# A change to a kernel

A Trainium2 kernel in raw Bass. Each change is traced through the code before it is run; then its result is given, and at the end why.

## The inputs

From the reference program:

~~~python
D_MODEL = 1024
BATCH = 1
SEQ = 512
DEPTH = 2
GDN_HEADS = 8
GDN_HEAD_DIM = 128
GDN_WIDTH = GDN_HEADS * GDN_HEAD_DIM
CONV_K = 4
GDN_CHUNK = 64
DSA_HEADS = 8
DSA_HEAD_DIM = 128
DSA_WIDTH = DSA_HEADS * DSA_HEAD_DIM
IDX_HEADS = 8
IDX_HEAD_DIM = 64
TOPK_MAX = 256
DSA_QBLK = 64
ROPE_THETA = 10000.0
FF_DIM = -(-8 * D_MODEL // (3 * 256)) * 256
NORM_EPS = 1e-6
IN_SIZES = (
    3 * GDN_WIDTH,
    GDN_WIDTH,
    GDN_HEADS,
    GDN_HEADS,
    3 * DSA_WIDTH,
    IDX_HEADS * IDX_HEAD_DIM,
    IDX_HEAD_DIM,
    IDX_HEADS,
    D_MODEL,
    D_MODEL,
)
IN_COLS = 3 * GDN_WIDTH + GDN_WIDTH + 2 * GDN_HEADS + 3 * DSA_WIDTH + IDX_HEADS * IDX_HEAD_DIM + IDX_HEAD_DIM + IDX_HEADS + 2 * D_MODEL
kernel_name = "hybrid_gdn_dsa_gated_block"
_drawn_inputs = setup_inputs
def setup_inputs(seed: int = 0) -> dict:
    key = jax.random.key(seed)
    ks = jax.random.split(key, 15)
    f32 = jnp.float32
    def normal(k, shape, scale):
        return jax.random.normal(k, shape, f32) * scale
    def gain(k, shape):
        return 1.0 + 0.02 * jax.random.normal(k, shape, f32)
    x = normal(ks[0], (BATCH, SEQ, D_MODEL), 1.0)
    norm_mix = gain(ks[1], (DEPTH, D_MODEL))
    w_in = normal(ks[2], (DEPTH, D_MODEL, IN_COLS), D_MODEL ** -0.5)
    conv_w = normal(ks[3], (DEPTH, CONV_K, 3 * GDN_WIDTH), CONV_K ** -0.5)
    a_log = jnp.log(jax.random.uniform(ks[4], (DEPTH, GDN_HEADS), f32, minval=1.0, maxval=16.0))
    dt = jnp.exp(jax.random.uniform(ks[5], (DEPTH, GDN_HEADS), f32, minval=math.log(1e-3), maxval=math.log(1e-1)))
    dt_bias = dt + jnp.log(-jnp.expm1(-dt))
    gdn_norm = gain(ks[6], (DEPTH, GDN_HEAD_DIM))
    w_out_gdn = normal(ks[7], (DEPTH, GDN_WIDTH, D_MODEL), GDN_WIDTH ** -0.5)
    w_out_dsa = normal(ks[8], (DEPTH, DSA_WIDTH, D_MODEL), DSA_WIDTH ** -0.5)
    w_o = normal(ks[9], (DEPTH, D_MODEL, D_MODEL), D_MODEL ** -0.5)
    norm_ffn = gain(ks[10], (DEPTH, D_MODEL))
    w_gate_up = normal(ks[11], (DEPTH, D_MODEL, 2 * FF_DIM), D_MODEL ** -0.5)
    w_down = normal(ks[12], (DEPTH, FF_DIM, D_MODEL), FF_DIM ** -0.5)
    norm_final = gain(ks[13], (D_MODEL,))
    return {"x": x, "norm_mix": norm_mix, "w_in": w_in, "conv_w": conv_w, "a_log": a_log,
            "dt_bias": dt_bias, "gdn_norm": gdn_norm, "w_out_gdn": w_out_gdn, "w_out_dsa": w_out_dsa,
            "w_o": w_o, "norm_ffn": norm_ffn, "w_gate_up": w_gate_up, "w_down": w_down,
            "norm_final": norm_final}
def setup_inputs(seed=0):
    import zlib
    import numpy as np
    out = dict(_drawn_inputs(seed))
    spreads = {}
    factors = {'gdn_norm': 4.998, 'norm_final': 7.504, 'norm_ffn': 3.983}
    for name, (base, spread) in spreads.items():
        noise = np.random.default_rng([zlib.crc32(name.encode()), seed]).standard_normal(out[name].shape)
        drawn = base * np.exp(spread * noise) if base else spread * noise
        out[name] = __import__('jax').numpy.asarray(drawn.astype(out[name].dtype))
    for name, factor in factors.items():
        out[name] = (out[name] * factor).astype(out[name].dtype)
    return out
~~~

## The kernel

This version passes the check below. Parts that the changes do not touch are left out, as marked.

~~~python
from contextlib import ExitStack
import numpy as np
import concourse.bass as bass
from concourse import mybir
P = 128
F32 = mybir.dt.float32
F32R = mybir.dt.float32r
ALU = mybir.AluOpType
ACT = mybir.ActivationFunctionType
DEPTH, SEQ, D = 2, 512, 1024
KD = D // P
NH, HD = 8, 128
NC = SEQ // P
# ... lines 14 to 38 left out
HALF = KD // 2
HALVES = 2 * TILES * DEPTH
RING = 6
# ... lines 42 to 49 left out
LEVELS = [1, 2, 4, 8, 16, 32, 64]
TOP = LEVELS[-1]
FIRST = 3
SB = LEVELS[FIRST]
NB = P // SB
M_ID, M_ONE, M_INCL, M_STRICT, M_CNEG, M_BLOCK, M_ROW, M_LEVEL = 0, 1, 2, 3, 4, 5, 6, 7
# ... lines 56 to 60 left out
        self.sem, self.names = sem, names
        self.start = len(names) + 1
        self.at = {n: self.start + i + 1 for i, n in enumerate(names)}
        assert len(self.at) == len(names)
        self.cursor = 0
    def after(self, turn, name):
        return turn * len(self.names) + self.at[name]
    def done(self, turns):
        return turns * len(self.names) + self.start
    def step(self, name):
        assert self.names[self.cursor % len(self.names)] == name, (name, self.names[self.cursor % len(self.names)])
        self.cursor += 1
        return self.sem
def hybrid_trunk(nc, x_t, w_tiles, vecs_in, mats_in, rope_in, out_t):
    with ExitStack() as ctx:
# ... lines 76 to 78 left out
        def sb(name, shape, dt=F32, at=None):
            size = int(np.prod(shape)) * 4
            if at is None:
                at = place[0]
                place[0] += -(-size // 32) * 32
            return nc.alloc_sbuf_tensor_at(name, [P, *shape], dt, offset=at)
        ROW = SEQ * 4
# ... lines 86 to 120 left out
        ident, ones = mats[:, M_ID, :], mats[:, M_ONE, :]
# ... lines 122 to 131 left out
        nxt = slot(10) + 64
        conv_acc = [sb(f"conv_acc{j}", [SEQ], at=nxt + j * ROW) for j in range(2)]
        conv_tanh = [sb(f"conv_tanh{j}", [SEQ], at=nxt + (2 + j) * ROW) for j in range(2)]
        nxt += 4 * ROW
        def per_head(name, k, shape=(NC, P)):
            return [sb(f"{name}{s}", list(shape), at=nxt + (k * 2 + s) * ROW) for s in range(2)]
        q_f = per_head("q_f", 0)
        k_f = per_head("k_f", 1)
        v_f = per_head("v_f", 2)
        z_raw = per_head("z_raw", 3)
        z_act = per_head("z_act", 4)
        sq_q = per_head("sq_q", 5)
        decay = per_head("decay", 5)
        k_b = per_head("k_b", 6)
        k_sq = per_head("k_sq", 7)
        decay_s = per_head("decay_s", 7)
        mt = [per_head("mt_even", 8), per_head("mt_odd", 7)]
        w_t = per_head("w_t", 8)
        k_bg = per_head("k_bg", 9)
# ... lines 151 to 160 stand in the diff
        a_t = per_head("a_t", 16)
        qk_t = per_head("qk_t", 17)
        front0 = slot(8) + 64
        dx0, dxs, dx1, dxt, rq, rk = (sb(n, [SEQ], at=front0 + j * ROW)
                                      for j, n in enumerate(("dx0", "dxs", "dx1", "dxt", "rq", "rk")))
        dv = sb("dv", [SEQ], at=slot(52))
        d_tanh = sb("d_tanh", [SEQ], at=slot(53))
        sg0 = slot(14) + 64
        ob0 = sg0 + KD * ROW
        rest0 = ob0 + NH * ROW
# ... lines 171 to 173 left out
        s_m = [sb(f"s_m{j}", [SEQ], at=rest0 + (1 + j) * ROW) for j in range(NC)]
        p_t = [sb(f"p_t{j}", [NC, P], at=rest0 + (1 + NC + j) * ROW) for j in range(NC)]
# ... lines 176 to 182 left out
        m_g = [sb(f"m_g{j}", [SEQ], at=front0 + (2 + j) * ROW) for j in range(2)]
        m_m = [sb(f"m_m{j}", [SEQ], at=front0 + (4 + j) * ROW) for j in range(2)]
# ... lines 185 to 190 left out
        bank = [ctx.enter_context(nc.psum_tensor(f"bank{b}", [P, SEQ], F32)) for b in range(8)]
        dense = bank[:2]
        bx = [bank[2], bank[5]]
        by = [bank[3], bank[6]]
        bz = [bank[4], bank[7]]
        def chunks(t):
            return t[:, :].rearrange("p (c t) -> p c t", c=NC)
        def over_free(col):
# ... lines 199 to 204 stand in the diff
        s_rope = sem_of("rope_landed")
        s_x = [sem_of(f"x_landed{k}") for k in range(KD // 2)]
        s_out = sem_of("output_stored")
        landed = [sem_of(f"w_landed{i}") for i in range(RING)]
# ... lines 209 to 213 left out
        def steps(name, names):
            made = Steps(sem_of(name), names)
            every_step[name.rsplit("_", 1)[1]].append(made)
            return made
# ... lines 218 to 223 stand in the diff
            return [f"{n}{s}" for n in names for s in range(2)]
        def two_of(*names):
            return [f"{n}{j}" for j in range(2) for n in names]
# ... lines 227 to 231 left out
        rms_p = steps("rms_pe", ["ss", "bc"])
        nrm_a = steps("ffnnorm_act", [n for m in ks for n in (f"hi{m}", f"sq{m}")] + ["sqrt"])
        nrm_v = steps("ffnnorm_dve", ["lo0", "lo1"] + [n for m in range(2, KD) for n in (f"sum{m - 1}", f"lo{m}")] + ["var", "rstd", "scale"])
        nrm_p = steps("ffnnorm_pe", ["ss", "bc"])
# ... lines 236 to 240 left out
                      + ["w_col", "ab_col", "xa", "nxa", "abs", "u", "d", "m", "den", "rden", "lnm", "lny", "log1p",
                         "relu", "soft", "g", "b1", "beta", "total", "gam", "togo"]
                      + [f"acc{t}_{i}" for t, i in IR] + [f"mask{t}" for t in TOPK_TILES])
        idx_p = steps("idx_pe", ["w_tr", "cum"] + [f"lg{t}_{i}" for t, i in IR])
# ... lines 245 to 258 stand in the diff
        top_v = steps("topk_dve", [m for r in range(ROUNDS) for m in
                                   [f"max{r}_{t}" for t in TOPK_TILES] + [f"held{r}"] + [f"take{r}_{t}" for t in TOPK_TILES]])
        bias_v = steps("bias_dve", [f"bias{t}" for t in TOPK_TILES])
        dsa_fa = steps("dsafront_act", ["xq", "xsq", "xk", "xsk", "xv", "ga"])
        dsa_fv = steps("dsafront_dve", ["cq", "snq", "q", "ck", "snk", "k", "ga"])
        dsa_p = steps("dsa_pe", ["vt"] + [f"S{t}" for t in qt4] + [m for t in qt4 for m in (f"T{t}", f"O{t}")])
        dsa_v = steps("dsa_dve", ["go0", "m0", "n0", "go1", "m1", "n1", "go2", "m2", "n2", "i0", "p0", "go3", "m3", "n3", "i1", "p1", "i2", "p2", "i3", "p3"])
        dsa_a = steps("dsa_act", ["vt"] + [f"e{t}" for t in qt4] + [f"T{t}" for t in qt4] + ["o"])
# ... lines 267 to 273 left out
        dn_p = steps("down_pe", [f"m{m}" for m in ks if m % HALF < HALF - 1])
        dn_v = steps("down_dve", [f"h{m}" for m in ks])
        fin_v = steps("final_dve", [f"y{k}" for k in ks])
# ... lines 277 to 284 stand in the diff
                weight = FILL_WEIGHT[tiles]
                total = sum(weight.get(n, 1) for n in SPOTS)
                upto = [round(tiles * 3 * KD * sum(weight.get(n, 1) for n in SPOTS[:i + 1]) / total) for i in range(len(SPOTS))]
                self.products = {n: b - a for n, a, b in zip(SPOTS, [0, *upto], upto)}
# ... lines 289 to 291 left out
                if tiles == len(FR):
                    spot = {1: ("kk", "kk", "qk", "sub", "T0_")}
# ... lines 294 to 315 left out
        def _(pool):
            start_counts(pool, "pool")
            made = [0]
            def w_lo_through(u):
                while made[0] <= min(u, HALVES - 1):
                    j = made[0] % RING
                    pool.wait_ge(s_hi, made[0] + 1)
                    nc.gpsimd.tensor_tensor(w_lo[j][:], w_raw[j][:], w_hi[j][:].bitcast(F32), ALU.subtract).then_inc(s_lo, 1)
# ... lines 324 to 326 left out
            def gdn(l, i, first, tiles):
                t = l * PAIRS + i
                plan = Plan(tiles)
                def stages(*names):
                    for n in names:
                        for m in plan.ends[n]:
                            w_lo_after(l, first + m)
                def mask(L):
                    for s in range(2):
                        if L == FIRST:
                            pool.wait_ge(gdn_v.sem, gdn_v.after(t, f"at{s}"))
# ... lines 338 to 344 stand in the diff
                    pool.wait_ge(gdn_a.sem, gdn_a.after(t, f"exp{s}"))
                    nc.gpsimd.tensor_tensor(decay_s[s][:], decay[s][:], mat4(M_STRICT), ALU.mult).then_inc(gdn_g.step(f"ds{s}"), 1)
                stages("vt")
                for s in range(2):
                    pool.wait_ge(gdn_v.sem, gdn_v.after(t, f"at{s}"))
                    by_block = "p c (g i) -> p c g i"
                    nc.gpsimd.tensor_tensor(mt[0][s][:].rearrange("p c (i g) -> p c g i", i=SB), a_t[s][:].rearrange(by_block, i=SB),
                                            mat4(M_BLOCK).rearrange(by_block, i=SB), ALU.mult).then_inc(gdn_g.step(f"dg{s}"), 1)
                stages("kbT", "kk", "qk")
                mask(FIRST)
                for s in range(2):
                    pool.wait_ge(gdn_a.sem, gdn_a.after(t, f"eg{s}"))
                    nc.gpsimd.tensor_tensor(q_d[s][:], q_d[s][:], q_f[s][:], ALU.mult).then_inc(gdn_g.step(f"qd{s}"), 1)
                stages("sub", "T0_")
                mask(FIRST + 1)
# ... lines 360 to 366 stand in the diff
                            nc.gpsimd.tensor_tensor(qk_t[s][:], qk_t[s][:], mat4(M_INCL), ALU.mult).then_inc(gdn_g.step(f"qm{s}"), 1)
                    if L == FIRST + 1:
# ... lines 369 to 376 stand in the diff
                    pool.wait_ge(rms_a.sem, rms_a.after(turn, f"hi{k}"))
                    nc.gpsimd.tensor_tensor(xn_lo[:, k, :], sq[:, k, :], xn_hi[:, k, :].bitcast(F32), ALU.subtract).then_inc(rms_g.step(f"lo{k}"), 1)
            w_lo_through(0)
# ... lines 380 to 387 left out
        def _(act):
# ... lines 389 to 400 left out
            def copy(dst, src, scale=1.0):
                return nc.scalar.activation(dst, src, ACT.Copy, scale=scale)
# ... lines 403 to 407 left out
            def rms_hi(turn):
                for k in ks:
                    act.wait_ge(rms_v.sem, rms_v.after(turn, f"y{k}"))
                    copy(xn_hi[:, k, :], sq[:, k, :]).then_inc(rms_a.step(f"hi{k}"), 1)
# ... lines 412 to 416 left out
            def index(l):
                for j in range(5):
# ... lines 419 to 422 left out
                    copy(ix0[j % 2][:], dense[j % 2][:]).then_inc(idx_a.step(f"x{j}"), 1)
                    swap(ixs[j % 2], dense[j % 2], IHD // 2, P if j < 4 else IHD).then_inc(idx_a.step(f"xs{j}"), 1)
                act.wait_ge(idx_v.sem, idx_v.after(l, "r4"))
                copy(ik[IHD:, :], ik[:IHD, :]).then_inc(idx_a.step("k2"), 1)
# ... lines 427 to 453 left out
            def front(l, i, m, during, split_next=True):
# ... lines 455 to 466 left out
                else:
# ... lines 468 to 473 left out
                    copy(conv_acc[b][:], dense[j][:], scale=tap).then_inc(front_a.step(f"tap{m}"), 1)
# ... lines 475 to 479 left out
            def gdn(l, i, tiles, tile_of):
                t = l * PAIRS + i
                plan = Plan(tiles)
                def stages(*names):
                    for n in names:
                        for m, what in plan.steps[n]:
                            if what == "tanh":
                                front_tanh(l, i + 1, m)
                        for m in plan.ends[n]:
                            tile_of(m)
                for s in range(2):
                    act.wait_ge(front_a.sem, front_a.after(t, f"raw{3 + 4 * s}"))
                    act.wait_ge(gdn_v.sem, gdn_v.done(t))
                    nc.scalar.activation(z_act[s][:], z_raw[s][:], ACT.Tanh, scale=0.5).then_inc(gdn_a.step(f"ztanh{s}"), 1)
                for s in range(2):
                    act.wait_ge(front_v.sem, front_v.after(t, f"silu{4 * s + 2}"))
                    nc.scalar.activation(sq_q[s][:], q_f[s][:], ACT.Square).then_inc(gdn_a.step(f"sqq{s}"), 1)
                for s in range(2):
                    act.wait_ge(gdn_p.sem, gdn_p.after(t, f"kt{s}"))
                    for c in range(NC):
                        last = nc.scalar.activation(k_sq[s][:, c, :], chunks(bx[s])[:, c, :], ACT.Square, accum_out=rinv[:, s, 1, c:c + 1])
                    last.then_inc(gdn_a.step(f"sqk{s}"), 1)
                act.wait_ge(gdn_v.sem, gdn_v.after(t, "vark"))
                nc.scalar.activation(rinv[:, :, 1, :], rinv[:, :, 1, :], ACT.Sqrt).then_inc(gdn_a.step("sqrtk"), 1)
                stages("kt", "gb")
                act.wait_ge(gdn_v.sem, gdn_v.after(t, "varq1"))
                nc.scalar.activation(rinv[:, :, 0, :], rinv[:, :, 0, :], ACT.Sqrt).then_inc(gdn_a.step("sqrtq"), 1)
                stages("ss")
                for s in range(2):
                    act.wait_ge(gdn_v.sem, gdn_v.after(t, f"ga{s}"))
                    nc.scalar.activation(decay[s][:], decay[s][:], ACT.Exp).then_inc(gdn_a.step(f"exp{s}"), 1)
                stages("vt")
                def evac(name, dst, src, scale=1.0):
                    for s in range(2):
                        act.wait_ge(gdn_p.sem, gdn_p.after(t, f"{name}{s}"))
                        rows = src[s] if len(src[s].shape) == 3 else chunks(src[s])
                        copy(dst[s][:], rows, scale=scale).then_inc(gdn_a.step(f"{name}{s}"), 1)
                    stages(name)
                evac("kbT", kbT, bx)
                for s in range(2):
# ... lines 520 to 532 stand in the diff
                stages(*STAGES[STAGES.index("V0_"):STAGES.index("oss")])
                for s in range(2):
                    act.wait_ge(gdn_p.sem, gdn_p.after(t, f"O{NC - 1}_{s}"))
                    nc.scalar.activation(o_sq[s][:], chunks(bz[s]), ACT.Square).then_inc(gdn_a.step(f"osq{s}"), 1)
                for s in range(2):
                    copy(o_s[s][:], chunks(bz[s])).then_inc(gdn_a.step(f"o{s}"), 1)
                stages("oss")
                act.wait_ge(gdn_v.sem, gdn_v.after(t, "ovar"))
                nc.scalar.activation(ocol[:], ocol[:], ACT.Sqrt).then_inc(gdn_a.step("osqrt"), 1)
                stages("obc")
            def dsa_front(l, hd, m, between=None):
# ... lines 544 to 547 left out
                if m < 2:
# ... lines 549 to 551 left out
                    copy(x0[:], dense[j][:]).then_inc(dsa_fa.step(f"x{n}"), 1)
                    swap(xs, dense[j], HD // 2, P).then_inc(dsa_fa.step(f"xs{n}"), 1)
                elif m == 2:
                    if hd > 0:
                        act.wait_ge(dsa_p.sem, dsa_p.after(t - 1, "vt"))
                    copy(dv[:], dense[j][:]).then_inc(dsa_fa.step("xv"), 1)
# ... lines 558 to 563 left out
            def dsa(l, hd, ahead):
                t = l * NH + hd
                act.wait_ge(dsa_p.sem, dsa_p.after(t, "vt"))
                copy(v_tok[:], chunks(bank[2])).then_inc(dsa_a.step("vt"), 1)
# ... lines 568 to 578 left out
                for q in qt4:
                    act.wait_ge(dsa_p.sem, dsa_p.after(t, f"T{q}"))
                    copy(p_t[q][:, :q + 1, :], chunks(bank[3 + q])[:, :q + 1, :]).then_inc(dsa_a.step(f"T{q}"), 1)
# ... lines 582 to 584 left out
                copy(o_b[:, hd, :], bank[7][:]).then_inc(dsa_a.step("o"), 1)
# ... lines 586 to 681 left out
        def _(dve):
            start_counts(dve, "dve")
            V = nc.vector
            def tile_done(l, n):
                dve.wait_ge(s_tile, 2 * (l * TILES + n + 1))
            def tt_(out, a, b, op):
                return V.tensor_tensor(out, a, b, op)
# ... lines 689 to 696 left out
                dve.wait_ge(rms_p.sem, rms_p.after(turn, "ss"))
# ... lines 698 to 715 left out
            def index(l):
# ... lines 717 to 773 left out
                for u, (t, i) in enumerate(IR):
# ... lines 775 to 779 left out
                    if i == 0:
                        ins = V.tensor_scalar(left[t][:], irl[u % 2][:, :n], w_col[:, t, 0:1], None, ALU.mult)
                    else:
                        ins = stt(left[t][:], irl[u % 2][:, :n], w_col[:, t, i:i + 1], left[t][:], ALU.mult, ALU.add)
# ... lines 784 to 826 left out
            def gdn(l, i, tiles, tile_of):
# ... lines 828 to 831 left out
                def stages(*names):
                    for n in names:
                        for m, what in plan.steps[n]:
                            if what != "tanh":
                                front(l, i + 1, m, what, True)
                        if tile_of:
                            for m in plan.ends[n]:
                                tile_of(m)
                        if n in topk_at:
                            topk(t, *topk_at[n])
# ... lines 842 to 865 left out
                for s in range(2):
                    dve.wait_ge(gdn_p.sem, gdn_p.after(t, f"gb{s}"))
# ... lines 868 to 871 left out
                for s in range(2):
                    dve.wait_ge(gdn_p.sem, gdn_p.after(t, f"vt{s}"))
                    stt(v_b[s][:], chunks(bz[s]), 0.5, over_free(hcol[:, s, 0, :]), ALU.mult, ALU.mult).then_inc(gdn_v.step(f"vb{s}"), 1)
                dve.wait_ge(gdn_a.sem, gdn_a.after(t, "sqrtq"))
# ... lines 876 to 881 left out
                for s in range(2):
                    dve.wait_ge(gdn_p.sem, gdn_p.after(t, f"kk{s}"))
                    dve.wait_ge(gdn_g.sem, gdn_g.after(t, f"ds{s}"))
# ... lines 885 to 890 left out
                whole, step_col = in_blocks(bank[7][:, :2 * NC * SB]), in_blocks(bank[7][:, 2 * NC * SB:4 * NC * SB])
                V.tensor_copy(inv[:], rows_of_block).then_inc(gdn_v.step("inv0"), 1)
                for s in range(2):
                    dve.wait_ge(gdn_g.sem, gdn_g.after(t, f"dg{s}"))
# ... lines 895 to 901 left out
                for s in range(2):
                    dve.wait_ge(gdn_p.sem, gdn_p.after(t, f"qk{s}"))
                    for c in range(NC):
                        last = stt(qk_t[s][:, c, :], chunks(bx[s])[:, c, :], rinv[:, s, 1, c:c + 1], decay[s][:, c, :], ALU.mult, ALU.mult)
                    last.then_inc(gdn_v.step(f"qk{s}"), 1)
                upper = bank[4][:].rearrange("p (sc j i) -> p sc j i", j=SB, i=SB)
                dve.wait_ge(gdn_p.sem, gdn_p.after(t, "sub"))
                for j in range(SB - 1):
                    n = SB - 1 - j
                    dve.wait_ge(gdn_v.sem, gdn_v.after(t, f"inv{j}"))
                    tt_(step_col[:, :, :n], inv[:, :, j:j + 1].to_broadcast([P, 2 * NC, n]), upper[:, :, j, j + 1:], ALU.mult).then_inc(gdn_v.step(f"col{j}"), 1)
                    dve.wait_ge(gdn_v.sem, gdn_v.after(t, f"col{j}"))
                    tt_(inv[:, :, j + 1:], inv[:, :, j + 1:], step_col[:, :, :n], ALU.subtract).then_inc(gdn_v.step(f"inv{j + 1}"), 1)
                dve.wait_ge(gdn_v.sem, gdn_v.after(t, f"inv{SB - 1}"))
                V.tensor_copy(whole, inv[:]).then_inc(gdn_v.step("whole"), 1)
                dve.wait_ge(gdn_v.sem, gdn_v.after(t, "whole"))
                for s in range(2):
                    spots = [P, NC, NB, SB]
# ... lines 920 to 934 stand in the diff
                        dve.wait_ge(gdn_p.sem, gdn_p.after(t, f"V{c}_{s}"))
                        V.tensor_copy(v_new[s][:], chunks(bx[s])[:, c, :]).then_inc(gdn_v.step(f"V{c}_{s}"), 1)
                    stages(f"V{c}_")
                    if c < NC - 1:
                        for s in range(2):
                            dve.wait_ge(gdn_p.sem, gdn_p.after(t, f"S{c}_{s}"))
                            src = chunks(by[s])[:, c, :]
                            if c == 0:
                                ins = V.tensor_copy(state[s][0][:], src)
                            else:
                                ins = stt(state[s][c % 2][:], state[s][(c - 1) % 2][:], htotal[:, s, c:c + 1], src, ALU.mult, ALU.add)
                            ins.then_inc(gdn_v.step(f"S{c}_{s}"), 1)
                        stages(f"S{c}_")
                    stages(f"O{c}_")
                for s in range(2):
                    dve.wait_ge(gdn_p.sem, gdn_p.after(t, f"oss{s}"))
                    tt_(ocol[:, s, :], bx[s][:, :NC], fq[:, 1, s, :], ALU.mult).then_inc(gdn_v.step(f"ox{s}"), 1)
# ... lines 952 to 954 left out
                dve.wait_ge(gdn_a.sem, gdn_a.after(t, "osqrt"))
                V.reciprocal(ocol[:], ocol[:]).then_inc(gdn_v.step("orinv"), 1)
                dve.wait_ge(gdn_v.sem, gdn_v.after(t, "orinv"))
                tt_(ocol[:], ocol[:], fq[:, 0], ALU.mult).then_inc(gdn_v.step("orf"), 1)
                for s in range(2):
                    dve.wait_ge(gdn_p.sem, gdn_p.after(t, f"obc{s}"))
                    stt(o_s[s][:], o_s[s][:], vec[:, V_GDN:V_GDN + 1], chunks(by[s]), ALU.mult, ALU.mult).then_inc(gdn_v.step(f"ou{s}"), 1)
# ... lines 962 to 1029 left out
            for l in range(DEPTH):
# ... lines 1031 to 1067 left out
                dve.wait_ge(nrm_p.sem, nrm_p.after(l, "ss"))
# ... lines 1069 to 1074 left out
                for i in range(KF // 2):
                    t = l * (KF // 2) + i
                    for j in range(2):
                        one = 2 * i + j
# ... lines 1079 to 1103 left out
        def _(pe):
            start_counts(pe, "pe")
            def mm(out, lhsT, rhs, start=True, stop=True):
                return nc.tensor.matmul(out, lhsT, rhs, start=start, stop=stop)
            class Dense:
# ... lines 1109 to 1115 left out
                def issue(self, count):
                    for n in range(self.n, min(self.n + count, self.products)):
                        m, k, p = n // (3 * KD), n // 3 % KD, n % 3
                        u = 2 * (self.l * TILES + self.first + m) + k // HALF
                        if k == 0 and p == 0:
                            self.bank_free(m)
                        if k % HALF == 0 and p == 0:
                            pe.wait_ge(s_lo, u + 1)
                        if p != 1:
                            self.x_ready(m, k, p == 2)
                        w = w_lo if p == 1 else w_hi
                        hi, lo = self.x(m)
                        ins = mm(self.banks[m % len(self.banks)][:], w[u % RING][:, k % HALF, :], (lo if p == 2 else hi)[:, k, :],
                                 start=(k == 0 and p == 0), stop=(k == KD - 1 and p == 2))
                        if k % HALF == HALF - 1 and p == 2:
                            ins.then_inc(s_tile, 1)
                    self.n += count
# ... lines 1133 to 1156 left out
            def columns(dst, src):
                for c in range(NC):
                    last = nc.tensor.transpose(chunks(dst)[:, c, :], src[:, c, :], ident)
                return last
            def per_chunk(dst, lhsT, rhs):
                for c in range(NC):
                    last = mm(chunks(dst)[:, c, :], lhsT[:, c, :], rhs[:, c, :])
                return last
# ... lines 1165 to 1205 left out
            def dsa_front(l, hd):
                def bank_free(m):
                    t = l * NH + hd
                    if m >= 2:
                        pe.wait_ge(dsa_fa.sem, dsa_fa.after(t, f"xs{'qk'[m - 2]}"))
# ... lines 1211 to 1217 left out
            def gdn(l, i, d, tiles):
                t = l * PAIRS + i
                dense_after = Plan(tiles).products
                d.issue(dense_after["start"])
                for s in range(2):
# ... lines 1223 to 1226 left out
                    columns(bx[s], k_f[s]).then_inc(gdn_p.step(f"kt{s}"), 1)
                d.issue(dense_after["kt"])
                for s in range(2):
                    if s == 0:
                        pe.wait_ge(gdn_v.sem, gdn_v.after(t, "hcol"))
                    spread(by[s], hcol[:, s, 3, :]).then_inc(gdn_p.step(f"gb{s}"), 1)
                d.issue(dense_after["gb"])
                for s in range(2):
                    pe.wait_ge(gdn_a.sem, gdn_a.after(t, f"sqq{s}"))
                    for c in range(NC):
                        last = mm(bz[s][:, c:c + 1], sq_q[s][:, c, :], ones[:, 0:1])
                    last.then_inc(gdn_p.step(f"ss{s}"), 1)
                d.issue(dense_after["ss"])
                for s in range(2):
                    pe.wait_ge(front_v.sem, front_v.after(t, f"silu{4 * s}"))
                    pe.wait_ge(gdn_v.sem, gdn_v.after(t, f"varq{s}"))
                    columns(bz[s], v_f[s]).then_inc(gdn_p.step(f"vt{s}"), 1)
                d.issue(dense_after["vt"])
                for s in range(2):
                    pe.wait_ge(gdn_v.sem, gdn_v.after(t, f"kd{s}"))
                    columns(bx[s], k_b[s]).then_inc(gdn_p.step(f"kbT{s}"), 1)
                d.issue(dense_after["kbT"])
                for s in range(2):
                    pe.wait_ge(gdn_v.sem, gdn_v.after(t, f"vb{s}"))
                    pe.wait_ge(gdn_a.sem, gdn_a.after(t, f"kbT{s}"))
                    per_chunk(bz[s], k_f[s], kbT[s]).then_inc(gdn_p.step(f"kk{s}"), 1)
                d.issue(dense_after["kk"])
                for s in range(2):
                    per_chunk(bx[s], k_f[s], q_f[s]).then_inc(gdn_p.step(f"qk{s}"), 1)
                d.issue(dense_after["qk"])
                pe.wait_ge(gdn_v.sem, gdn_v.after(t, "row"))
                mm(bank[4][:], mats[:, M_BLOCK, :], packed_rows[:].rearrange("p sc j i -> p (sc j i)")).then_inc(gdn_p.step("sub"), 1)
                d.issue(dense_after["sub"])
                for s in range(2):
                    pe.wait_ge(gdn_v.sem, gdn_v.after(t, f"i0_{s}"))
                    if s == 0:
# ... lines 1263 to 1301 stand in the diff
                    per_chunk(by[s], k_bg[s], tt[s]).then_inc(gdn_p.step(f"w{s}"), 1)
                d.issue(dense_after["w"])
                pe.wait_ge(gdn_g.sem, gdn_g.after(t, "qm1"))
                for c in range(NC):
                    for s in range(2):
                        out = chunks(bx[s])[:, c, :]
                        last = mm(out, tt[s][:, c, :], v_b[s][:, c, :], True, c == 0)
                        if c:
                            pe.wait_ge(gdn_v.sem, gdn_v.after(t, f"S{c - 1}_{s}"))
                            if c == 1:
                                pe.wait_ge(gdn_a.sem, gdn_a.after(t, f"w{s}"))
                            last = mm(out, w_t[s][:, c, :], state[s][(c - 1) % 2][:], False, True)
                        last.then_inc(gdn_p.step(f"V{c}_{s}"), 1)
                    d.issue(dense_after[f"V{c}_"])
                    if c < NC - 1:
                        for s in range(2):
                            if c == 0:
                                pe.wait_ge(gdn_a.sem, gdn_a.after(t, f"w{s}"))
                            pe.wait_ge(gdn_v.sem, gdn_v.after(t, f"V{c}_{s}"))
                            mm(chunks(by[s])[:, c, :], k_dec[s][:, c, :], v_new[s][:]).then_inc(gdn_p.step(f"S{c}_{s}"), 1)
                        d.issue(dense_after[f"S{c}_"])
                    for s in range(2):
# ... lines 1324 to 1327 left out
                        mm(out, v_new[s][:], qk_t[s][:, c, :], c == 0, True).then_inc(gdn_p.step(f"O{c}_{s}"), 1)
                    d.issue(dense_after[f"O{c}_"])
                for s in range(2):
                    pe.wait_ge(gdn_a.sem, gdn_a.after(t, f"osq{s}"))
                    for c in range(NC):
                        last = mm(bx[s][:, c:c + 1], o_sq[s][:, c, :], ones[:, 0:1])
                    last.then_inc(gdn_p.step(f"oss{s}"), 1)
                d.issue(dense_after["oss"])
                for s in range(2):
                    if s == 0:
                        pe.wait_ge(gdn_v.sem, gdn_v.after(t, "orf"))
                    spread(by[s], ocol[:, s, :]).then_inc(gdn_p.step(f"obc{s}"), 1)
                d.finish()
            def dsa(l, hd, d, last_head=False):
# ... lines 1342 to 1347 left out
                columns(bank[2], chunks(dv)).then_inc(dsa_p.step("vt"), 1)
                pe.wait_ge(dsa_fv.sem, dsa_fv.after(t, "k"))
                for q in qt4:
                    n = (q + 1) * P
                    mm(bank[3 + q][:, :n], rq[:, q * P:(q + 1) * P], rk[:, :n]).then_inc(dsa_p.step(f"S{q}"), 1)
# ... lines 1353 to 1368 left out
            for l in range(DEPTH):
# ... lines 1370 to 1441 left out
                def down_products(m, kk, start=False, stop=False):
# ... lines 1443 to 1448 left out
                    ins = mm(bank[m][:], w_lo[j][:, r, :], mid_hi[:, kk, :], False, stop)
# ... lines 1450 to 1480 left out
def weight_tiles(w_in, w_out_gdn, w_out_dsa, w_o, w_gate_up, w_down):
# ... lines 1482 to 1489 left out
    for l in range(DEPTH):
        sizes = (gw, gw, gw, gw, NH, NH, gw, gw, gw, IH * IHD, IHD, IH, D, D)
        qa, ka, va, z, a, b, qb, kb, vb, qi, ki, wi, ga, gb = np.split(w_in[l], np.cumsum(sizes)[:-1], 1)
# ... lines 1493 to 1499 left out
    whole = np.concatenate(tiles).reshape(-1, P, 2, HALF, P)
# ... lines 1501 to 1514 left out
def rope_rows():
    rows = []
    for dim in (HD, IHD):
# ... lines 1518 to 1520 left out
        rows.append(np.tile(np.concatenate([c, c]), (P // dim, 1)))
        rows.append(np.tile(np.concatenate([-s, s]), (P // dim, 1)))
# ... lines 1523 to 1541 left out
~~~

## The check

Each version is built for the chip and then run in the instruction-level simulator with its race detector on. The run must end, and the outputs must be finite and agree with the reference within bounds. A version can fail by a data race, a semaphore race, a deadlock, NaN or inf, wrong values, a read of memory that it has not written, or a refusal by the build. The simulator fills memory that was never written with NaN and refuses most reads of bytes that still belong to an earlier tile. The race detector takes semaphore waits and drains, with what follows from them, as order. Queue order serves between TensorE's matmuls and transposes, except in the row-tile case below; on another engine it does not order a compute instruction's write after an earlier compute instruction's read, whatever the distance. It also counts as data races, when nothing orders them, two engines on one PSUM bank and 32-partition quadrant, reads included; two matmuls from different row tiles of one tiling mode into one bank and quadrant; and two Pool instructions in which different Q7 cores both read or both write the same 16 partitions, the cores being counted from each operand's start partition. A wait on an engine's compute instruction covers its earlier compute instructions. Most reads of SBUF or PSUM bytes last written under another tensor's name are refused, padding included.

## Change 1, to the kernel above

~~~diff
--- before.py
+++ after.py
@@ -151,10 +151,13 @@
         k_dec = per_head("k_dec", 10)
         v_b = per_head("v_b", 11)
         p1 = per_head("p1", 12)
+        p1_packed = sb("p1_packed", [2 * NC, TOP], at=nxt + 24 * ROW)
         o_s = per_head("o_s", 12)
         kbT = per_head("kbT", 13)
         t_m = per_head("t_m", 13)
         o_sq = per_head("o_sq", 13)
+        t_m_both = sb("t_m_both", [2 * NC, P], at=nxt + 26 * ROW)
+        tt_both = sb("tt_both", [2 * NC, P], at=nxt + 28 * ROW)
         packed_rows = sb("packed_rows", [2 * NC, SB, SB], at=nxt + 26 * ROW)
         tt = per_head("tt", 14)
         q_d = per_head("q_d", 15)
@@ -199,6 +202,16 @@
             return col.unsqueeze(2).to_broadcast([P, NC, P])
         def odd_blocks(x, L):
             return x[:, :, :].rearrange("p c (g two b) -> p (c g) two b", two=2, b=LEVELS[L])[:, :, 1, :]
+        def half(h):
+            return slice(h * TOP, (h + 1) * TOP)
+        def square_of(x, h):
+            return x[half(h), :, half(h)]
+        def in_bank(b, h):
+            return b[half(h), :].rearrange("p (i n) -> p i n", i=2 * NC)
+        def evens(x, L):
+            return x.rearrange("p i (g two b) -> p i g two b", two=2, b=LEVELS[L])[:, :, :, 0, :]
+        def odds(x, L):
+            return x.rearrange("p i (g two b) -> p i g two b", two=2, b=LEVELS[L])[:, :, :, 1, :]
         def mat4(j):
             return mats[:, j, :].unsqueeze(1).to_broadcast([P, NC, P])
         s_in = sem_of("constants_landed")
@@ -218,6 +231,7 @@
         ks = range(KD)
         qt4 = range(NC)
         LV = range(FIRST, len(LEVELS))
+        LOW = LV[:-1]
         FR = [(s, n) for s in range(2) for n in "vkqz"]
         CV = [m for m, (s, n) in enumerate(FR) if n != "z"]
         def two(*names):
@@ -245,14 +259,14 @@
         front_a = steps("front_act", [f"{w}{m}" for m in range(len(FR)) for w in (("tap", "tanh") if m in CV else ("raw",))])
         front_v = steps("front_dve", ["conv_w"] + [f"{w}{m}" for m in CV for w in ("t0_", "t1_", "t2_", "silu")])
         STAGES = (["kt", "gb", "ss", "vt", "kbT", "kk", "qk", "sub", "T0_"]
-                  + [m for L in LV for m in (f"P{L}_", f"U{L}_", f"T{L}_")][:-1] + ["w"]
+                  + [m for L in LOW for m in (f"P{L}_", f"Y{L}_", f"U{L}_")] + [f"P{LV[-1]}_", f"U{LV[-1]}_", "w"]
                   + [m for c in range(NC) for m in (f"V{c}_", f"S{c}_", f"O{c}_") if m != f"S{NC - 1}_"] + ["oss", "obc"])
         gdn_p = steps("gdn_pe", [m for st in STAGES for m in (["sub"] if st == "sub" else two(st))])
         gdn_a = steps("gdn_act", two("ztanh", "sqq", "sqk") + ["sqrtk", "sqrtq"] + two("exp", "kbT", "eg", "T0_")
-                      + [m for L in LV for m in two(f"P{L}_", f"T{L}_")][:-2] + two("w", "osq", "o") + ["osqrt"])
+                      + [m for L in LV for m in two(f"P{L}_")] + two("w", "osq", "o") + ["osqrt"])
         gdn_v = steps("gdn_dve", ["hcol", "htot", "zact0", "zact1", "vark", "rinvk", "fac", "kb0", "kd0", "kb1", "kd1"] + two("varq", "ga", "vb")
                       + ["rinvq", "fq", "fq2"] + two("at") + ["inv0", "red0", "red1", "row"] + two("qk") + [m for j in range(SB - 1) for m in (f"col{j}", f"inv{j + 1}")] + ["whole"] + two("i0_")
-                      + [m for L in LV for m in two(f"U{L}_")]
+                      + [m for L in LOW for m in two(f"Y{L}_", f"U{L}_")] + two(f"U{LV[-1]}_")
                       + [m for c in range(NC) for m in two(f"V{c}_", f"S{c}_")][:-2]
                       + two("ox") + ["ovar", "orinv", "orf"] + two("ou", "og"))
         gdn_g = steps("gdn_pool", two("ds", "dg", "mt3_", "qd", "mt4_", "mt5_", "qm", "mt6_", "kbg"))
@@ -277,8 +291,9 @@
         def start_counts(eng, name):
             for x in every_step[name]:
                 eng.sem_inc(x.sem, x.start)
-        FILL_WEIGHT = {8: {"start": 4.5, "gb": 4, "ss": 1.5, "qk": 4.5, "sub": 7.3, "T0_": 0.5, "P3_": 0.6, "w": 0.8, "oss": 3},
-                       4: {"start": 4.5, "kt": 2, "gb": 4, "ss": 1.5, "qk": 4, "sub": 6, "w": 0.8, "oss": 3}}
+        LEVEL_FILL = {m: x for L in LOW for m, x in ((f"P{L}_", 1.6), (f"Y{L}_", 0), (f"U{L}_", 0.8))}
+        FILL_WEIGHT = {8: {"start": 4.5, "gb": 4, "ss": 1.5, "qk": 4.5, "sub": 7.3, "T0_": 1.4, "w": 0.8, "oss": 3, **LEVEL_FILL},
+                       4: {"start": 4.5, "kt": 2, "gb": 4, "ss": 1.5, "qk": 4, "sub": 6, "T0_": 1.4, "w": 0.8, "oss": 3, **LEVEL_FILL}}
         SPOTS = ["start", *STAGES]
         class Plan:
             def __init__(self, tiles):
@@ -338,7 +353,7 @@
                         elif L == FIRST + 1:
                             pool.wait_ge(gdn_v.sem, gdn_v.after(t, f"red{s}"))
                         else:
-                            pool.wait_ge(gdn_p.sem, gdn_p.after(t, f"P{L - 2}_{s}"))
+                            pool.wait_ge(gdn_p.sem, gdn_p.after(t, f"P{L - 2}_1"))
                         nc.gpsimd.tensor_tensor(mt[L % 2][s][:], a_t[s][:], mat4(M_LEVEL + L - FIRST), ALU.mult).then_inc(gdn_g.step(f"mt{L}_{s}"), 1)
                 stages("kt", "gb", "ss")
                 for s in range(2):
@@ -360,7 +375,7 @@
                 for L in LV:
                     if L + 2 < len(LEVELS):
                         mask(L + 2)
-                    stages(f"P{L}_", f"U{L}_")
+                    stages(f"P{L}_", *([f"Y{L}_"] if L in LOW else []), f"U{L}_")
                     if L == FIRST:
                         for s in range(2):
                             pool.wait_ge(gdn_v.sem, gdn_v.after(t, f"qk{s}"))
@@ -369,8 +384,6 @@
                         for s in range(2):
                             pool.wait_ge(gdn_v.sem, gdn_v.after(t, f"kb{s}"))
                             nc.gpsimd.tensor_tensor(k_bg[s][:], k_b[s][:], over_free(hcol[:, s, 1, :]), ALU.mult).then_inc(gdn_g.step(f"kbg{s}"), 1)
-                    if L < LV[-1]:
-                        stages(f"T{L}_")
                 stages(*STAGES[STAGES.index("w"):])
             def xn_lo_of(turn):
                 for k in POOL_LO:
@@ -520,13 +533,11 @@
                     nc.scalar.activation(q_d[s][:], chunks(by[s]), ACT.Exp).then_inc(gdn_a.step(f"eg{s}"), 1)
                 stages("kk", "qk", "sub")
                 evac("T0_", t_m, by)
-                for L in LV[:-2]:
-                    evac(f"P{L}_", p1, bx)
-                    stages(f"U{L}_")
-                    evac(f"T{L}_", t_m, by)
-                evac(f"P{LV[-2]}_", p1, bx)
-                stages(f"U{LV[-2]}_")
-                evac(f"T{LV[-2]}_", [x[:TOP, :, :TOP] for x in t_m], [chunks(x)[:TOP, :, :TOP] for x in by])
+                for L in LOW:
+                    for h in range(2):
+                        act.wait_ge(gdn_p.sem, gdn_p.after(t, f"P{L}_{h}"))
+                        copy(p1_packed[half(h), :, :], in_bank(bx[h], h)).then_inc(gdn_a.step(f"P{L}_{h}"), 1)
+                    stages(f"P{L}_", f"Y{L}_", f"U{L}_")
                 evac(f"P{LV[-1]}_", [x[TOP:, :, :TOP] for x in p1], [chunks(x)[:TOP, :, :TOP] for x in bx])
                 stages(f"U{LV[-1]}_")
                 evac("w", w_t, by, scale=-1.0)
@@ -920,15 +931,24 @@
                     tt_(tt[s][:].rearrange("p c (g i) -> p c g i", i=SB), whole[:, s * NC:(s + 1) * NC, :].unsqueeze(2).to_broadcast(spots),
                         mat4(M_BLOCK).rearrange("p c (g i) -> p c g i", i=SB), ALU.mult).then_inc(gdn_v.step(f"i0_{s}"), 1)
                 stages("sub", "T0_")
-                for L in LV:
+                for L in LOW:
                     stages(f"P{L}_")
-                    for s in range(2):
-                        dve.wait_ge(gdn_p.sem, gdn_p.after(t, f"U{L}_{s}"))
-                        rows = TOP if L == LV[-1] else P
-                        tt_(odd_blocks(tt[s], L)[:rows], odd_blocks(tt[s], L)[:rows], odd_blocks(chunks(bz[s]), L)[:rows], ALU.subtract).then_inc(gdn_v.step(f"U{L}_{s}"), 1)
-                    stages(f"U{L}_")
-                    if L < LV[-1]:
-                        stages(f"T{L}_")
+                    for h in range(2):
+                        dve.wait_ge(gdn_p.sem, gdn_p.after(t, f"Y{L}_{h}"))
+                        old = evens(square_of(t_m_both, h), L)
+                        tt_(old, old, evens(in_bank(by[h], h), L), ALU.subtract).then_inc(gdn_v.step(f"Y{L}_{h}"), 1)
+                    for h in range(2):
+                        dve.wait_ge(gdn_p.sem, gdn_p.after(t, f"U{L}_{h}"))
+                        old = odds(square_of(tt_both, h), L)
+                        tt_(old, old, odds(in_bank(bz[h], h), L), ALU.subtract).then_inc(gdn_v.step(f"U{L}_{h}"), 1)
+                    stages(f"Y{L}_", f"U{L}_")
+                L = LV[-1]
+                stages(f"P{L}_")
+                for s in range(2):
+                    dve.wait_ge(gdn_p.sem, gdn_p.after(t, f"U{L}_{s}"))
+                    old = tt[s][:TOP, :, TOP:]
+                    tt_(old, old, chunks(bz[s])[:TOP, :, TOP:], ALU.subtract).then_inc(gdn_v.step(f"U{L}_{s}"), 1)
+                stages(f"U{L}_")
                 stages("w")
                 for c in range(NC):
                     for s in range(2):
@@ -1263,39 +1283,52 @@
                         pe.wait_ge(gdn_a.sem, gdn_a.after(t, "eg1"))
                     columns(by[s], tt[s]).then_inc(gdn_p.step(f"T0_{s}"), 1)
                 d.issue(dense_after["T0_"])
-                for L in LV:
-                    for s in range(2):
-                        pe.wait_ge(gdn_g.sem, gdn_g.after(t, f"mt{L}_{s}"))
-                        pe.wait_ge(gdn_a.sem, gdn_a.after(t, f"T{L - 1 if L > FIRST else 0}_{s}"))
-                        if L == FIRST:
-                            pe.wait_ge(gdn_v.sem, gdn_v.after(t, f"qk{s}"))
-                        if L == LV[-1]:
-                            for c in range(NC):
-                                last = mm(chunks(bx[s])[:TOP, c, :TOP], mt[L % 2][s][:TOP, c, TOP:], t_m[s][:TOP, c, :TOP])
-                        else:
-                            last = per_chunk(bx[s], mt[L % 2][s], t_m[s])
-                        last.then_inc(gdn_p.step(f"P{L}_{s}"), 1)
+                halves = [(i, h) for i in range(2 * NC) for h in range(2)]
+                def products(name, out, lhsT, rhs):
+                    for i, h in halves:
+                        ins = mm(out(i, h), lhsT(i, h), rhs(i, h))
+                        if i == 2 * NC - 1:
+                            ins.then_inc(gdn_p.step(f"{name}{h}"), 1)
+                for L in LOW:
+                    masked = [square_of(mt[L % 2][s], h) for s in range(2) for h in range(2)]
+                    whole = [square_of(t_m_both, h) for h in range(2)]
+                    turned = [square_of(tt_both, h) for h in range(2)]
+                    packed_p = [p1_packed[half(h), :, :] for h in range(2)]
+                    pe.wait_ge(gdn_g.sem, gdn_g.after(t, f"mt{L}_1"))
+                    if L == FIRST:
+                        pe.wait_ge(gdn_a.sem, gdn_a.after(t, "T0_1"))
+                        pe.wait_ge(gdn_v.sem, gdn_v.after(t, "qk1"))
+                    else:
+                        pe.wait_ge(gdn_v.sem, gdn_v.after(t, f"Y{L - 1}_1"))
+                    products(f"P{L}_", lambda i, h: in_bank(bx[h], h)[:, i, :],
+                             lambda i, h: masked[2 * (i // NC) + h][:, i % NC, :], lambda i, h: whole[h][:, i, :])
                     d.issue(dense_after[f"P{L}_"])
-                    for s in range(2):
-                        pe.wait_ge(gdn_a.sem, gdn_a.after(t, f"P{L}_{s}"))
-                        for c in range(NC):
-                            one = slice(c, c + 1)
-                            if L == LV[-1]:
-                                last = mm(chunks(bz[s])[:TOP, c, TOP:], p1[s][TOP:, c, :TOP], tt[s][TOP:, c, TOP:])
-                            else:
-                                last = mm(odd_blocks(chunks(bz[s])[:, one], L), p1[s][:, c, :], odd_blocks(tt[s][:, one], L))
-                        last.then_inc(gdn_p.step(f"U{L}_{s}"), 1)
+                    pe.wait_ge(gdn_a.sem, gdn_a.after(t, f"P{L}_1"))
+                    if L > FIRST:
+                        pe.wait_ge(gdn_v.sem, gdn_v.after(t, f"U{L - 1}_1"))
+                    products(f"Y{L}_", lambda i, h: evens(in_bank(by[h], h), L)[:, i],
+                             lambda i, h: turned[h][:, i, :], lambda i, h: evens(packed_p[h], L)[:, i])
+                    d.issue(dense_after[f"Y{L}_"])
+                    products(f"U{L}_", lambda i, h: odds(in_bank(bz[h], h), L)[:, i],
+                             lambda i, h: packed_p[h][:, i, :], lambda i, h: odds(turned[h], L)[:, i])
                     d.issue(dense_after[f"U{L}_"])
-                    if L < LV[-1]:
-                        for s in range(2):
-                            pe.wait_ge(gdn_v.sem, gdn_v.after(t, f"U{L}_{s}"))
-                            if L == LV[-2]:
-                                for c in range(NC):
-                                    last = nc.tensor.transpose(chunks(by[s])[:TOP, c, :TOP], tt[s][:TOP, c, :TOP], ident[:TOP, :TOP])
-                            else:
-                                last = columns(by[s], tt[s])
-                            last.then_inc(gdn_p.step(f"T{L}_{s}"), 1)
-                        d.issue(dense_after[f"T{L}_"])
+                L = LV[-1]
+                for s in range(2):
+                    pe.wait_ge(gdn_g.sem, gdn_g.after(t, f"mt{L}_{s}"))
+                    if s == 0:
+                        pe.wait_ge(gdn_v.sem, gdn_v.after(t, f"Y{L - 1}_0"))
+                    for c in range(NC):
+                        last = mm(chunks(bx[s])[:TOP, c, :TOP], mt[L % 2][s][:TOP, c, TOP:], t_m[s][:TOP, c, :TOP])
+                    last.then_inc(gdn_p.step(f"P{L}_{s}"), 1)
+                d.issue(dense_after[f"P{L}_"])
+                for s in range(2):
+                    pe.wait_ge(gdn_a.sem, gdn_a.after(t, f"P{L}_{s}"))
+                    if s == 0:
+                        pe.wait_ge(gdn_v.sem, gdn_v.after(t, f"U{L - 1}_1"))
+                    for c in range(NC):
+                        last = mm(chunks(bz[s])[:TOP, c, TOP:], p1[s][TOP:, c, :TOP], tt[s][TOP:, c, TOP:])
+                    last.then_inc(gdn_p.step(f"U{L}_{s}"), 1)
+                d.issue(dense_after[f"U{L}_"])
                 for s in range(2):
                     pe.wait_ge(gdn_g.sem, gdn_g.after(t, f"kbg{s}"))
                     pe.wait_ge(gdn_v.sem, gdn_v.after(t, f"U{LV[-1]}_{s}"))
~~~

### Trace

**1. The hunks, in order.**
- SBUF: three new tensors, `p1_packed` [8, 64] at `nxt + 24 * ROW`, `t_m_both` [8, 128] at `nxt + 26 * ROW`, `tt_both` [8, 128] at `nxt + 28 * ROW`.
- Helpers `half`, `square_of`, `in_bank`, `evens`, `odds`; `LOW = LV[:-1]`, that is L = 3, 4, 5.
- Step lists: `T{L}_` goes, `Y{L}_` joins `STAGES`, `gdn_p` and `gdn_v`; `gdn_a` loses `T3_` to `T5_`.
- `FILL_WEIGHT` gains `LEVEL_FILL`.
- Pool: `mask` waits on `P{L - 2}_1`; its `stages` calls are renamed.
- ACT: copies `in_bank(bx[h], h)` into `p1_packed`; the `T` evacuations into `t_m` are removed, except `T0_`.
- DVE: `Y` subtracts `by[h]` from `t_m_both`, `U` subtracts `bz[h]` from `tt_both`; the last level stays on `tt[s]`.
- PE: `products` issues 64-row matmuls alternating h into `bx[h]`, `by[h]`, `bz[h]`, with new waits; the last level reads `t_m[s]`, `p1[s]`, `tt[s]`.

**2. Addresses.** `ROW` is 2048 bytes and `per_head` places `name{s}` at `nxt + (k * 2 + s) * ROW`. So `p1` and `o_s` (k = 12) take rows 24 and 25, `kbT`, `t_m` and `o_sq` (k = 13) rows 26 and 27, `tt` (k = 14) rows 28 and 29. `p1_packed` is 8 × 64 × 4 = 2048 bytes, row 24. `t_m_both` and `tt_both` are 4096 bytes each, rows 26–27 and 28–29. No space is added: each new tensor is a second name over existing bytes, passed by `sb` to `alloc_sbuf_tensor_at(name, ...)`.

**3. Step orders.** PE steps run P3_0, P3_1, Y3_0, Y3_1, U3_0, U3_1, on to U5_1, then P6_, U6_, w. `products` increments at i = 7, for h = 0 then h = 1, which matches `two(st)`. ACT steps P3_0 to P5_1, then `evac` gives P6_0, P6_1, matching `two(f"P{L}_")` over `LV`. DVE gives Y3_0, Y3_1, U3_0, U3_1 per level and then U6_0, U6_1; `two` puts the name outermost, so the list agrees. The assert in `Steps.step` holds. Lines 289 to 315 of `Plan` are partly left out, so its use of stage names is not traced.

**4. Shapes and tiles.** For P, h = 1, i = 5: `masked[2 * 1 + 1][:, 1, :]` is `mt[L % 2][1][64:128, 1, 64:128]`, the rhs is `t_m_both[64:128, 5, 64:128]`, and the output is `bank[5][64:128]`, columns 320 to 383. Start partitions agree at 64. The Trainium skill, "TensorE: Matmul & The Clock Gate", requires the tile position to follow the operands' start partitions at 0, 32, 64 or 96, which 0 and 64 meet. For Y at L = 3, b = 8: `evens(...)[:, i]` is [64, 4, 8] on both output and rhs; at L = 5 it is [64, 1, 32]. The DVE `tt_` has one SBUF and one PSUM input on the same partitions. The operands are legal as printed.

**5. Two row tiles in one bank?** Within `LOW`, h = 0 writes banks 2, 3, 4 on partitions 0–63 and h = 1 writes banks 5, 6, 7 on partitions 64–127, so neighbours share neither bank nor quadrant. At L = 6, P6_1 writes `bank[5][:64]` from row tile 0, quadrants that h = 1 never used. U6_0 writes `bank[4][:64]` from row tile 64, where U5_0 wrote from row tile 0. The line `pe.wait_ge(gdn_v.sem, gdn_v.after(t, f"U{L - 1}_1"))` orders it: DVE's U5_1 follows its U5_0, which waited on PE's U5_0. Every matmul has `start=True, stop=True`, so no accumulation group is open.

**6. First use of `t_m_both`.** Who writes rows 26–27 before P3, and under which name? The last writer is ACT: `evac("T0_", t_m, by)` runs `copy(dst[s][:], rows, ...)` with `dst = t_m`, tensors named `t_m0` and `t_m1`. The first access under the new name is the first matmul of `products("P3_", ...)`, i = 0, h = 0, whose rhs is `whole[0][:, 0, :]`, that is `t_m_both[0:64, 0, 0:64]`, a read. The wait `gdn_a.after(t, "T0_1")` orders it after both copies, so the timing is sound. The only write to `t_m_both` is DVE's `tt_(old, old, evens(in_bank(by[h], h), L), ALU.subtract)`, which waits on PE's Y3, later than P3, and itself reads first. The check refuses most reads of bytes last written under another tensor's name. This read meets bytes owned by `t_m0`, at t = 0, on every schedule.

**7. Does the passing code read across names?** Its printed aliases are written before they are read: `decay` over `sq_q` is produced in the `ga` step, `mt_odd` over `decay_s` is written by `mask`, `o_sq` and `o_s` are ACT outputs, `w_t` is an `evac` destination. None of them makes a cross-name read, so nothing there softens step 6.

**8. The other aliases.** `tt[s]` is written by DVE's `i0_{s}` under `tt0` and `tt1`; Y3 then reads `turned[h][:, i, :]` from `tt_both`, a second cross-name read. In the other direction, P6 reads `t_m[s][:TOP, c, :TOP]` after DVE wrote even blocks under `t_m_both`, and U6 and `per_chunk(by[s], k_bg[s], tt[s])` read `tt[s]` after writes under `tt_both`. `p1_packed` is written whole by the two ACT copies before Y3 reads it, and `p1[s][TOP:, :, :TOP]` is written by `evac` before U6, so those two are clean.

**9. Ordering inside the levels.** P4 overwrites `bx[h]`, read by ACT's P3_h: PE waited on ACT's P3_1 before Y3. ACT's P4_h overwrites `p1_packed`, read by U3: it waits on PE's P4_h, issued after U3, and the wait covers PE's earlier instructions. Y4 overwrites `by[h]` after the `Y3_1` wait; U4 overwrites `bz[h]` after the `U3_1` wait, which also orders reads of `tt_both`. DVE's U3_h writes `tt_both`, read by Y3, after waiting on PE's later U3_h. Pool's `mask(5)` overwrites `mt[1][s]`, read by all of P3, after `P3_1`, the last of the sixteen matmuls. These close.

**10. Last level.** P6 waits on `Y5_0` only and reads partitions 0–63 of both `t_m[s]`, exactly the h = 0 half. ACT's P6_0 writes `p1[0][64:]` over `p1_packed`, after PE's P6_0, which follows U5. The `w` matmul writes all of `by[s]` after DVE's `U6_s`, which covers its Y5 reads. No wait points at a step that depends on the waiter, so no cycle appears; each semaphore has one incrementing engine.

**11. Weighing.** Step names, shapes, banks and waits trace clean, and the build has no printed cause to refuse. The read of `t_m_both` in the first P3 matmul, over bytes last written as `t_m0`, is certain on every schedule and comes before the `tt_both` read in Y3 and before any question of values. The run is expected to stop there with a refused read of another tensor's bytes.

Verdict before the run: it reads memory that it has not written, or goes out of bounds (chance of passing: 7 in 100).

### Result

The version read memory that it had not written, or went out of bounds.

~~~text
RuntimeError: Attempt to read data for sbuf tensor t_m_both_162 (id: 119) accessed memory that's potentially conflicting with
  - t_m0_158 (line 84, 
~~~

## Trying a fix

Step 6 found it: the message's `t_m_both` and `t_m0` are that step's two names for row 26. The same slip stands in step 8's `tt` and `tt_both`. Each buffer needs one owning tensor, with the per-head names as views of it.

~~~diff
--- before.py
+++ after.py
@@ -155,10 +155,10 @@
         o_s = per_head("o_s", 12)
         kbT = per_head("kbT", 13)
-        t_m = per_head("t_m", 13)
         o_sq = per_head("o_sq", 13)
         t_m_both = sb("t_m_both", [2 * NC, P], at=nxt + 26 * ROW)
+        t_m = [t_m_both[:, s * NC:(s + 1) * NC, :] for s in range(2)]
         tt_both = sb("tt_both", [2 * NC, P], at=nxt + 28 * ROW)
         packed_rows = sb("packed_rows", [2 * NC, SB, SB], at=nxt + 26 * ROW)
-        tt = per_head("tt", 14)
+        tt = [tt_both[:, s * NC:(s + 1) * NC, :] for s in range(2)]
         q_d = per_head("q_d", 15)
         a_t = per_head("a_t", 16)
~~~

The `T0_` copies and the `i0_` writes now fill `t_m_both` and `tt_both` under the names that P3 and Y3 read, and the last level uses the same owners. Addresses and waits stay as they were. Slicing a view again is already done on `dst` in `evac`. The remaining risks are the partly written `p1` over `p1_packed`, and left-out lines that may key on the removed `T{L}_` stages; both look smaller than the chance of a pass. Chance of passing: 80 in 100.

The patched version passed the check.

The run confirms that with `t_m` and `tt` as views of their wide tensors the refused read is gone; on a chip the patched version was not run. The try's "Each buffer needs one owning tensor" is stricter than the rule: row 24 keeps both `p1_packed` and `p1`, and passed, because the bytes read under each name were last written under that name. By the code the patch only quiets the check: instructions, addresses and waits are the same as before, and it gives up nothing of the change. The `tt` hunk was not run alone, so its need is unproven. The forecast's two risks, `p1` over `p1_packed` and the left-out lines, did not show.

## Why change 1 failed

The rule comes from the check: most reads of bytes last written under another tensor's name are refused, even when a wait orders them. The kernel before the change had the same `evac("T0_", t_m, by)`, but its matmuls read under the name `t_m`, so writer and reader agreed.

By the code only the checker objects: index `s * NC + c` is chunk c of `t_m[s]`, and `gdn_a.after(t, "T0_1")` orders the read (on a chip: not run).

The trace in hindsight. The forecast was right. Step 6 decided it, with the addresses of step 2.

Step 5, "Every matmul has `start=True, stop=True`, so no accumulation group is open": the `d.issue` matmuls in between use `start=(k == 0 and p == 0)`; their banks are set in left-out lines. Step 10, "P6 waits on `Y5_0` only": it also waits on Pool's `mt{L}_{s}`. Neither touched the outcome.

Step 7's claim that `ga` produces `decay` rested on left-out lines. The patched version's pass settles, for the simulator, step 3's open point on `Plan` and the orderings of steps 5, 9 and 10.

To carry over. When a change declares a second SBUF tensor over bytes of an existing one, find the last writer of those bytes before each read and compare the tensor names in both directions: this check refuses most cross-name reads even when a semaphore orders them.
